# A change to a kernel

A Trainium2 kernel in raw Bass. Each change is traced through the code before it is run; then its result is given, and at the end why.

## The inputs

From the reference program:

~~~python
D_MODEL = 1024
BATCH = 1
SEQ = 1024
DEPTH = 1
N_MEM = 256
Q_BLOCK = 128
RMS_EPS = 1e-6
NEG_INF = -1e30
ROPE_THETA = 10000.0
POS_OFFSET_MAX = 1024
DIFF_HEADS = 8
DIFF_HALF_DIM = 32
DIFF_V_DIM = 2 * DIFF_HALF_DIM
DIFF_QK_WIDTH = DIFF_HEADS * 2 * DIFF_HALF_DIM
DIFF_WIDTH = DIFF_HEADS * DIFF_V_DIM
MLA_HEADS = 8
MLA_Q_RANK = 256
MLA_KV_RANK = 128
MLA_NOPE_DIM = 64
MLA_ROPE_DIM = 32
MLA_QK_DIM = MLA_NOPE_DIM + MLA_ROPE_DIM
MLA_V_DIM = 64
MLA_WIDTH = MLA_HEADS * MLA_V_DIM
MIX_WIDTH = DIFF_WIDTH + MLA_WIDTH
IN_SPLITS = (DIFF_QK_WIDTH,
             2 * DIFF_QK_WIDTH,
             2 * DIFF_QK_WIDTH + DIFF_WIDTH,
             2 * DIFF_QK_WIDTH + DIFF_WIDTH + MLA_Q_RANK,
             2 * DIFF_QK_WIDTH + DIFF_WIDTH + MLA_Q_RANK + MLA_KV_RANK)
IN_PROJ_WIDTH = IN_SPLITS[-1] + MLA_ROPE_DIM
MEM_HEADS = 4
MEM_HEAD_DIM = 128
MEM_WIDTH = MEM_HEADS * MEM_HEAD_DIM
N_GROUPS = 4
EXPERTS_PER_GROUP = 8
N_EXPERTS = N_GROUPS * EXPERTS_PER_GROUP
def setup_inputs(seed=0):
    out = dict(first_inputs(seed))
    for name, value in second_inputs(seed + 1).items():
        if name != "x":
            out[name + "_2"] = value
    return out
def setup_inputs(seed=0):
    import zlib
    import numpy as np
    out = dict(_drawn_inputs(seed))
    spreads = {}
    factors = {'diff_lambda_k2': 7.369,
     'norm_cross_g': 5.804,
     'norm_mem_g': 4.333,
     'b_group_router': 11.488,
     'b_expert_router': 3.342,
     'fox_q_gain_2': 7.179,
     'fox_k_gain_2': 8.0,
     'mlstm_i_bias_2': 200.0,
     'mlstm_h_gain_2': 4.057,
     'swa_q_gain_2': 8.0,
     'swa_k_gain_2': 8.0,
     'swa_sinks_2': 200.0,
     'rel_bias_2': 3.206}
    for name, (base, spread) in spreads.items():
        noise = np.random.default_rng([zlib.crc32(name.encode()), seed]).standard_normal(out[name].shape)
        drawn = base * np.exp(spread * noise) if base else spread * noise
        out[name] = jnp.asarray(drawn.astype(out[name].dtype))
    for name, factor in factors.items():
        out[name] = (out[name] * factor).astype(out[name].dtype)
    return out
~~~

## The kernel

This version passes the check below. Parts that the changes do not touch are left out, as marked.

~~~python
from contextlib import ExitStack
import numpy as np
import concourse.bass as bass
from concourse import mybir
F32 = mybir.dt.float32
F32R = mybir.dt.float32r
I32 = mybir.dt.int32
U32 = mybir.dt.uint32
ALU = mybir.AluOpType
ACT = mybir.ActivationFunctionType
AX = mybir.AxisListType.X
P = 128
S = 1024
D = 1024
ST = S // P
KD = D // P
HALF = 512
# ... lines 18 to 21 left out
DIFF_W = DIFF_HEADS * DIFF_V
MLA_HEADS, MLA_QR, MLA_KVR, NOPE, ROPE, MLA_V = 8, 256, 128, 64, 32, 64
MLA_QK = NOPE + ROPE
MLA_W = MLA_HEADS * MLA_V
# ... lines 26 to 29 left out
MEM_T, MEM_HEADS, MEM_HD = 256, 4, 128
MEM_W = MEM_HEADS * MEM_HD
# ... lines 32 to 41 left out
HD = 64
C_FQ, C_FF, C_CU, C_MQ, C_MI, C_MO, C_SQ = 0, 768, 772, 1540, 2308, 2316, 2572
C_FV, C_MV, C_SV, C_GATES = 512, 2052, 3212, 3340
D_FF = 2816
FFC = D_FF // P
HALF_FF = FFC // 2
HID_A11, HID_S1, HID_S2, HID_S3, HID_A12, HID_A22, HID_S4 = range(7)
WINDOW = 128
GATE_SLOTS = 130
# ... lines 51 to 78 left out
class Core:
    def __init__(self, nc, ctx, dram, out, scratch):
        self.nc, self.ctx, self.dram, self.out = nc, ctx, dram, out
# ... lines 82 to 84 left out
        self.banks = [[ctx.enter_context(nc.semaphore(f"bank{n}_{i}")) for i in range(SEMS)] for n in range(2)]
        self.bank, self.taken = 0, 0
        self.soft = {n: ctx.enter_context(nc.semaphore(n)) for n in (
            "rows_gathered0", "rows_gathered1", *(f"outputs_gathered{b}" for b in range(4)),
            *(f"spare_weights{s}" for s in range(RAW + RAW_DOWN)))}
        self.heads_in = [ctx.enter_context(nc.semaphore(f"first_mixer_heads_in{b}")) for b in range(2)]
        self.query_turns = ctx.enter_context(nc.semaphore("query_turns"))
        self.memory_in = ctx.enter_context(nc.semaphore("memory_rows_in"))
        self.memory_kv_in = [ctx.enter_context(nc.semaphore(f"memory_kv_in{n}")) for n in range(4)]
        self.memory_out_in = ctx.enter_context(nc.semaphore("memory_out_in"))
        self.memory_steps = {n: ctx.enter_context(nc.semaphore(f"memory_{n}")) for n in (
            "squares", "means", "roots", "rstds", "scales", "turns", "gained")}
        self.odd_rows_kept = ctx.enter_context(nc.semaphore("odd_rows_kept"))
        self.row_weights_in = [ctx.enter_context(nc.semaphore(f"row_weights_in{b}")) for b in range(2)]
        self.expert_highs = ctx.enter_context(nc.semaphore("expert_up_highs"))
# ... lines 100 to 105 stand in the diff
            self.down_parts = pair(self, "moe_down_ws", [P, 2 * D], overlaid)
        self.X = sb("X", [P, ST, D])
        self.x_spilled = ctx.enter_context(nc.semaphore("x_spilled"))
        self.x_reloaded = ctx.enter_context(nc.semaphore("x_reloaded"))
# ... lines 110 to 117 left out
        for e in ("dve", "act", "pool"):
            self.chains[e] = Chain(ctx.enter_context(nc.semaphore(f"{e}_own")))
# ... lines 120 to 185 left out
    steps(0, per_round, before=False, own=True)
# ... lines 187 to 190 left out
def norm_turn(k, phase, X, tiles, gain, HT, rows_out=None, rows_gain=None, save=None):
    nc = k.nc
    pairs = tiles // 2
    with k.phase() as ctx:
# ... lines 195 to 203 left out
        even_squares, odd_squares, mean_ready, root_ready, rstd_ready, scaled_ready, turns, stored, kept0, kept1, highs, lows0, lows1, passed = k.sems(
            phase, "even_squares odd_squares mean_ready root_ready rstd_ready scaled_ready turns stored kept0 kept1 highs lows0 lows1 passed")
        kept, lows = (kept0, kept1), (lows0, lows1)
# ... lines 207 to 310 left out
def project_rows(k, phase, w, n_chunks, src, kc, dest, scale=1.0, gain=None, tokens=S, low=None, column_scale=None):
    nc = k.nc
    to_dram = not isinstance(dest, tuple)
    with k.phase() as ctx:
        raw = [k.sb(f"{phase}_w{b}", [P, kc, P], ctx=ctx) for b in range(2)]
        paired = isinstance(src, tuple)
        weights = [pair(k, f"{phase}_ws{b}", [P, kc, P], ctx) for b in range(2)] if paired else raw
        stage = [k.sb(f"{phase}_stage{b}", [P, tokens], F32R if low is not None else F32, ctx) for b in range(2)]
        low_stage = [k.sb(f"{phase}_low{b}", [P, tokens], F32R, ctx) for b in range(2)] if low is not None else None
        acc = [k.ps(f"{phase}_acc{b}", [P, max(tokens, HALF)], ctx) for b in range(2)]
# ... lines 321 to 325 left out
        w_in0, w_in1, products, split, passed, evacuated, stored0, stored1, highs = k.sems(
            phase, "w_in0 w_in1 products split passed evacuated stored0 stored1 highs")
        stores = 1 if low is None else 2
        w_in, stored = (w_in0, w_in1), (stored0, stored1)
        block = ctx.enter_context(nc.Block())
        pairs, tail = n_chunks // 2, n_chunks % 2
        w_view = w.rearrange("(c p) n -> p c n", p=P)
        def chunks(engine, body, start=0):
# ... lines 334 to 454 left out
        weights = k.sb(f"{phase}_w", [P, kc, n_cols], ctx=ctx)
        tokens = [k.sb(f"{phase}_tokens{b}", [P, kc, P], ctx=ctx) for b in range(2)]
        acc = [k.ps(f"{phase}_acc{b}", [P, 2 * HALF], ctx) for b in range(2)]
        w_in, copied, products, evacuated, passed = k.sems(phase, "w_in copied products evacuated passed")
# ... lines 459 to 503 left out
def project_values(k, phase, loads, n_cols, src, places, spare=None):
# ... lines 505 to 509 left out
    with k.phase() as ctx:
        raw = spare if spare is not None else k.sb(f"{phase}_w", [P, 2, per, n_cols], ctx=ctx)
        w = pair(k, f"{phase}_ws", [P, KD, n_cols], ctx)
        acc = [k.ps(f"{phase}_acc{b}", [P, count, HALF], ctx) for b in range(2)]
        w_in0, w_in1, w_in2, w_in3, highs, lows, products, evacuated = k.sems(
            phase, "w_in0 w_in1 w_in2 w_in3 highs lows products evacuated")
        w_in = (w_in0, w_in1, w_in2, w_in3)
# ... lines 517 to 554 left out
def project_residual(k, phase, w, src, kc, split_src=False):
    nc = k.nc
    with k.phase() as ctx:
        raw = [k.sb(f"{phase}_w{b}", [P, kc, P], ctx=ctx) for b in range(2)]
# ... lines 559 to 562 left out
        weights = [pair(k, f"{phase}_ws{b}", [P, kc, P], ctx) for b in range(2)] if paired else raw
        rows = [k.sb(f"{phase}_rows{b}", [P, S], ctx=ctx) for b in range(2)]
        acc = [k.ps(f"{phase}_acc{b}", [P, S], ctx) for b in range(2)]
        turned = [k.ps(f"{phase}_turned{b}", [P, ST, P], ctx) for b in range(2)]
        w_in0, w_in1, products, split, src_split, passed, evacuated, turns, added = k.sems(
            phase, "w_in0 w_in1 products split src_split passed evacuated turns added")
        w_in = (w_in0, w_in1)
        block = ctx.enter_context(nc.Block())
        w_view = w.rearrange("(c p) n -> p c n", p=P)
# ... lines 572 to 638 left out
def first_tokens(k, H, vd):
    nc = k.nc
    with k.phase() as ctx:
        gain_rows = k.sb("gain_rows", [N_GAINS, P], ctx=ctx)
        raw = [k.sb(f"ft_w{c}", [P, DIFF_W], ctx=ctx) for c in range(6)]
# ... lines 644 to 651 left out
        acc = [k.ps(f"ft_acc{b}", [P, DIFF_W], ctx) for b in range(2)]
# ... lines 653 to 657 left out
        w_in, x_in = (w_in0, w_in1, w_in2, w_in3), (x_in0, x_in1, x_in2, x_in3)
# ... lines 659 to 661 left out
        w_view = k.dram["w_in"][0].rearrange("(c p) n -> p c n", p=P)
# ... lines 663 to 671 left out
        def _(sp):
# ... lines 673 to 677 left out
            def load_weight(c):
                if c >= 4:
                    sp.wait_ge(w_highs, c - 3)
                if c >= 6:
                    sp.wait_ge(w_lows, c - 5)
                sp.dma_start(raw[c % 6][:], w_view[:, c, COL_VD:COL_CQ]).then_inc(w_in[c % 4], 16)
# ... lines 684 to 862 left out
def first_rows(k, H, vm, heads):
    nc = k.nc
    N, N_LATENT, KPE, FIRST_DIFF, HEADS_BEHIND = 12, 3, 3, 4, 5
    scale = MLA_QK ** -0.5
    with k.phase() as ctx:
        raw = [k.sb(f"fr_w{b}", [P, KD, P], ctx=ctx) for b in range(2)]
        weights = [pair(k, f"fr_ws{b}", [P, KD, P], ctx) for b in range(2)]
# ... lines 870 to 887 left out
        acc = [k.ps(f"fr_acc{b}", [P, S], ctx) for b in range(2)]
# ... lines 889 to 898 left out
        w_view = k.dram["w_in"][0].rearrange("(c p) n -> p c n", p=P)
# ... lines 900 to 1194 left out
        for tiles, col, sources in ((dq[b], 0, (high, high, low)), (dk[b], DIFF_QK, (high, low, high))):
# ... lines 1196 to 1201 left out
def twin_attention(k, heads, vd, vm, mix):
    nc = k.nc
    N = DIFF_HEADS * ST
    with k.phase() as ctx:
# ... lines 1206 to 1218 left out
        products, shifted, diff_exps, latent_exps, weighed, mixed, turns, copied, values, inverted, scaled, first_highs, first_lows, latent_highs, latent_lows = k.sems(
# ... lines 1220 to 1308 left out
        def _(dve):
# ... lines 1310 to 1340 left out
            def scale_head(h, kind):
                m, out, col = (0, diff_out, 0) if kind == "diff" else (2, latent_out, DIFF_W)
# ... lines 1343 to 1403 left out
def mixed_queries(k, qt, mem_t, W, memory, w, factor, gain):
# ... lines 1405 to 1407 left out
    with k.phase() as ctx:
        raw = [qt[:, n, :] for n in range(4)]
# ... lines 1410 to 1424 left out
        acc = k.ps("mix_acc", [P, D], ctx)
# ... lines 1426 to 1436 left out
        w_in, x_in = (w_in0, w_in1, w_in2, w_in3), (x_in0, x_in1, x_in2, x_in3)
        block = ctx.enter_context(nc.Block())
        w_view = w.rearrange("(c p) n -> p c n", p=P)
# ... lines 1440 to 1738 left out
def first_mixer(k):
    with ExitStack() as ctx:
# ... lines 1741 to 1747 left out
        H = pair(k, "mix_h", [P, KD, S], ctx)
        first_tokens(k, H, vd)
        vm = k.sb("vm", [P, ST, MLA_W], ctx=ctx)
        heads = twin_heads(k, H)
        first_rows(k, H, vm, heads)
        twin_attention(k, heads, vd, vm, k.X)
def memory_tiles(k, qt, mem_t, gained, memory, logits):
# ... lines 1755 to 1757 left out
    with k.phase() as ctx:
        kv, mem, raw = memory_views(memory)
        km = k.sb("mem_k", [P, MEM_HEADS, MEM_T], ctx=ctx)
        vm = k.sb("mem_v", [P, MEM_T // P, MEM_W], ctx=ctx)
# ... lines 1762 to 1774 left out
        acc = k.ps("cross_acc", [P, D], ctx)
# ... lines 1776 to 2055 left out
        both, before = sb("both", [P, ST, E]), sb("before", [P, ST + 1, E])
# ... lines 2057 to 2222 left out
    N = len(SEQUENCE)
# ... lines 2224 to 2459 left out
def mixer_rows(k, HT, vm, biases, sinks, spare, raw):
    nc = k.nc
    H, B, W2 = 4, 32, 3 * P
    w_in = k.dram["w_in_2"][0]
# ... lines 2464 to 2469 left out
    N = len(chunks)
    N_NORMED = 9
    with k.phase() as ctx:
        weights = [pair(k, f"pr_ws{b}", [P, KD, P], ctx) for b in range(2)]
# ... lines 2474 to 2488 left out
        acc = [k.ps(f"pr_acc{b}", [P, S], ctx) for b in range(2)]
# ... lines 2490 to 2500 left out
        w_view = w_in.rearrange("(c p) n -> p c n", p=P)
# ... lines 2502 to 2514 left out
        def _(sp):
            def load(j):
                sp.wait_ge(lows, j - 1)
                col = chunks[j][1]
                sp.dma_start(raw[j % 2][:, :, :], w_view[:, :, col:col + P]).then_inc(w_loaded[j % 2], 16)
# ... lines 2520 to 2531 left out
                sp.dma_start(k.scratch["mlstm_row"], top).then_inc(row_stored, 16)
# ... lines 2533 to 2541 stand in the diff
                sp.dma_start(bias[:, n:n + 1], k.dram[name].rearrange("l h -> h l")).then_inc(bias_in, 16)
            sp.dma_start(rel[:], k.dram["rel_bias_2"]).then_inc(rel_in, 16)
            sp.dma_start(sinks[:], k.dram["swa_sinks_2"].broadcast_to([P, 8])).then_inc(wb_loaded, 16)
            for j in range(2, N):
                load(j)
                if j >= 3:
# ... lines 2548 to 2555 stand in the diff
            sp.wait_ge(stored0, 16 * len([j for j in range(1, N) if j % 2 == 0]))
            sp.wait_ge(stored1, 16 * len([j for j in range(1, N) if j % 2 == 1]))
        @block.gpsimd
        def _(pool):
            nc.gpsimd.memset(ones, 1.0).then_inc(cleared, 1)
            nc.gpsimd.memset(vm[:, :, :, HD:HD + 1], 1.0).then_inc(cleared, 1)
# ... lines 2562 to 2570 left out
        def _(pe):
# ... lines 2572 to 2589 left out
            def turn_window(h):
                pe.wait_ge(wb_made, 4)
                pe.wait_ge(wb_loaded, 16 * 9)
                if h == 0:
                    pe.wait_ge(wb_rows, 3)
# ... lines 2595 to 2601 stand in the diff
                for c in range(KD):
                    for h in range(2):
                        last = add_product(nc, acc[j % 2][:, h * HALF:(h + 1) * HALF], part(weights[j % 2], slice(None), c, slice(None)),
                                           part(HT, slice(None), c, slice(h * HALF, (h + 1) * HALF)), c == 0, c == KD - 1)
# ... lines 2606 to 2615 left out
        def _(act):
            def high_part(j):
# ... lines 2618 to 2620 left out
                nc.scalar.activation(weights[j % 2][0][:], raw[j % 2][:], ACT.Copy).then_inc(highs, 1)
# ... lines 2622 to 2668 left out
        def _(dve):
            link = k.own("dve", dve)
            v = nc.vector
            def low_part(j):
                dve.wait_ge(highs, j + 1)
                v.tensor_tensor(weights[j % 2][1][:], raw[j % 2][:], weights[j % 2][0][:], ALU.subtract).then_inc(lows, 1)
# ... lines 2675 to 2761 left out
def swiglu_up(k, hidden, HT, w_next, early, up_first):
    nc = k.nc
    RING, BANKS, LEAD, PART = 8, 8, 6, KD // 2
    GATE1, UPSUM, GATE2, SUM2, SUM4, SUM3, UP2 = range(7)
    with k.phase() as ctx:
        raw = [up_first, k.sb("up_raw1", [P, 2, KD, P], ctx=ctx)]
# ... lines 2768 to 2780 left out
        w_in, (out_a, out_s, out1) = (k.up_weights_in, w_in1), k.halves_out
# ... lines 2782 to 3005 left out
        def _(pool):
            pool.wait_ge(w_sums, 4)
            for f in range(1, FFC):
# ... lines 3009 to 3015 left out
                pool.wait_ge(w_sums, 4 * f + 2)
# ... lines 3017 to 3023 stand in the diff
    PRODUCTS = U * KD
    with k.phase() as ctx:
        raw = k.sb("ga_w", [P, KD, P], ctx=ctx)
        weights = [pair(k, f"ga_ws{b}", [P, KD, P], ctx) for b in range(2)]
# ... lines 3028 to 3047 left out
        (head_in0, head_in1, row_in0, row_in1, w_in, mo_in, conv_in, conv_stored, stored0, stored1, highs, lows, gate_products,
         evacuated, products, turns, copied, values, shifted, exps, masked, made, scaled, sunk, squared, meaned,
         rooted, normed, y_turns, y_copied, y_gained, conv_made) = k.sems(
            "ga", "head_in0 head_in1 row_in0 row_in1 w_in mo_in conv_in conv_stored stored0 stored1 highs lows gate_products "
            "evacuated products turns copied values shifted exps masked made scaled sunk squared meaned "
# ... lines 3053 to 3056 left out
        w_view = k.dram["w_in_2"][0].rearrange("(c p) n -> p c n", p=P)
# ... lines 3058 to 3063 stand in the diff
            width = S - t * P
# ... lines 3065 to 3086 left out
        def slot_of(product):
            return max(i for i in range(2 * GATE_SLOTS) if bounds[i] <= product) // 2
# ... lines 3089 to 3094 left out
        y_groups = [("fox", rows_a, fox_y, c, q, 35 + 2 * c + q, 1 + 2 * c) for c in range(2) for q in range(2)]
        y_groups += [("lstm", rows_b, ml_y, c, q, 71 + 2 * c + q, 4) for c in range(2) for q in range(2)]
        y_groups += [("window", (rows_a, rows_b)[c // 2], swa_y, c, q, 64 + 16 * (c + 1) + 2 + q, 8 + 2 * c + 2)
# ... lines 3098 to 3103 left out
        conv_load = {66: 0, 76: 1}
        conv_step = {68 + 10 * c + i: (c, i) for c in range(2) for i in range(5)}
# ... lines 3106 to 3111 stand in the diff
                h, b = g % 4 if g < 8 else g - 8, g % 2
                if g >= 2:
# ... lines 3114 to 3123 left out
                else:
                    at_k = 512 + h // 4 * HD
                    sources = ((q[0:HD, :], k.scratch["swa_qk"][h * HD:(h + 1) * HD, :]),
# ... lines 3127 to 3132 stand in the diff
                elif h == 1:
                    sp.wait_ge(values, 4 * ST)
                else:
                    sp.wait_ge(exps, (4 + h - 1) * ST)
                sp.dma_start(row[h % 2][:], k.scratch["mlstm_row"][h:h + 1, :].broadcast_to([P, S])).then_inc(row_in[h % 2], 16)
# ... lines 3138 to 3146 stand in the diff
                sp.wait_ge(evacuated, u + 1)
                sp.dma_start(k.scratch["gates"][at:at + P, u % 2 * HALF:(u % 2 + 1) * HALF], stage[u % 2][:]).then_inc(stored[u % 2], 16)
            def load_conv(c):
                if c == 0:
                    sp.wait_ge(values, 8 * ST)
                else:
                    sp.wait_ge(conv_made, 1)
                    sp.dma_start(k.scratch["conv"][0:P, :], conv_out).then_inc(conv_stored, 16)
# ... lines 3155 to 3161 stand in the diff
            sp.dma_start(ml_y[:, :, :], k.scratch["mo"].rearrange("(c p) s -> p c s", p=P)).then_inc(mo_in, 16)
            for s in range(END):
                if s in row_load:
                    load_row(row_load.index(s))
                for j in split_at.get(s, ()):
                    if j + 1 < U // 2:
                        load_weight(j + 1)
                for u in evac_at.get(s, ()):
                    store_gate(u)
                if s % ST == 0 and 1 <= s // ST < 15:
# ... lines 3172 to 3177 stand in the diff
            sp.wait_ge(conv_stored, 32)
            for b in range(2):
# ... lines 3180 to 3190 left out
        def _(pe):
# ... lines 3192 to 3214 left out
            def multiply(n):
# ... lines 3216 to 3219 left out
                col = g * HD if g < 4 else 4 * HD + (g - 8) // 4 * HD
# ... lines 3221 to 3223 left out
                last.then_inc(values, 1)
            def add_up(n):
# ... lines 3226 to 3233 left out
                last.then_inc(values, 1)
# ... lines 3235 to 3245 left out
            def gates(quantum):
                for x in range(bounds[quantum], bounds[quantum + 1]):
                    u, c = x // KD, x % KD
                    j = u // 2
                    if c == 0:
                        if u % 2 == 0:
                            pe.wait_ge(lows, j + 1)
                        if u >= 2:
                            pe.wait_ge(evacuated, u - 1)
                    last = add_product(nc, gate_ps[u % 2][:], part(weights[j % 2], slice(None), c, slice(None)),
# ... lines 3256 to 3269 stand in the diff
                        add_up(s - 1)
                    else:
                        multiply(s - 1)
                if s in y_at:
                    turn_rows(y_at[s])
# ... lines 3275 to 3284 stand in the diff
                    act.wait_ge(stored[u % 2], 16 * (u // 2))
                nc.scalar.activation(stage[u % 2][:], gate_ps[u % 2][:], ACT.Copy).then_inc(evacuated, 1)
            def copy_turned(n):
                act.wait_ge(turns, turned_count(n) + 1)
                act.wait_ge(values, n)
# ... lines 3290 to 3296 left out
            def sink_exponentials(g):
                act.wait_ge(shifted, (g + 1) * ST)
                nc.scalar.activation(sink_exp[:, g % 2, :], least[:, g % 2, :], ACT.Exp, bias=sinks[:, g - 8:g - 7]).then_inc(sunk, 1)
# ... lines 3300 to 3346 left out
        def _(dve):
# ... lines 3348 to 3354 stand in the diff
                dve.wait_ge(products, n + 1)
# ... lines 3356 to 3360 left out
                else:
                    bias, bound = biases[:, g - 8, 2 * P - width:2 * P], neg_sinks[:, g - 8:g - 7]
# ... lines 3363 to 3375 left out
            def weigh(n):
# ... lines 3377 to 3379 left out
                dve.wait_ge(values, g * ST)
# ... lines 3381 to 3383 left out
            def scale_head(g):
                dve.wait_ge(values, (g + 1) * ST)
# ... lines 3386 to 3399 left out
            def divide(g):
                h = g - 4
                dve.wait_ge(values, (g + 1) * ST)
# ... lines 3403 to 3450 left out
            for s in range(END + 1):
# ... lines 3452 to 3471 left out
                    gain_rows(y_at[s - 1])
# ... lines 3473 to 3479 stand in the diff
        y_pair = [part(HT, slice(None), b, slice(None)) for b in range(4)] + [part(pair(k, f"mb_y{b}", [P, S], ctx), slice(None)) for b in range(4, RING)]
        w_pair = [part(HT, slice(None), 4 + b, slice(None)) for b in range(4)] + [part(pair(k, f"mb_w{b}", [P, D], ctx), slice(None)) for b in range(4, RING)]
        spare = k.sb("mb_spare", [P, KD, S], ctx=ctx)
        gated_part = k.sb("mb_part", [P, S], ctx=ctx)
        raw = [spare[:, b, :] for b in range(4)]
        gate = [spare[:, 4 + b, :] for b in range(4)]
        out_ps = [k.ps(f"mb_out{b}", [P, S], ctx) for b in range(4)]
        (w_in0, w_in1, w_in2, w_in3, gate_in0, gate_in1, gate_in2, gate_in3, y_in, w_highs, w_lows, y_highs, y_lows,
         products, gates, gated, totals, next_in) = k.sems(
            "mb", "w_in0 w_in1 w_in2 w_in3 gate_in0 gate_in1 gate_in2 gate_in3 y_in w_highs w_lows y_highs y_lows "
            "products gates gated totals next_in")
        w_in, gate_in = (w_in0, w_in1, w_in2, w_in3), (gate_in0, gate_in1, gate_in2, gate_in3)
        block = ctx.enter_context(nc.Block())
        chunks = [(n, c) for n, branch in enumerate(branches) for c in range(branch[2])]
        first_chunk = [sum(branch[2] for branch in branches[0:n]) for n in range(NB)]
        last_step = [KD * (n + 1) - 1 for n, _ in chunks]
        split_before = {q: g for q, g in zip(range(2, len(chunks)), (1, 3, 5, 7, 9, 11, 17, 19))}
# ... lines 3497 to 3516 stand in the diff
            load_weight(3)
            load_gate(2)
            load_gate(3)
            sp.dma_start(conv_y[:, :, :], k.scratch["conv"].rearrange("(c p) s -> p c s", p=P)).then_inc(y_in, 16)
            for g in range(4, KD * NB):
                if g - 4 < len(chunks) - 4:
                    load_weight(g)
                load_gate(g)
                if g >= 2 * KD + 4 and g % 2 == 0 and (g - 2 * KD) // 2 - 2 < len(next_raw):
                    c = (g - 2 * KD) // 2 - 2
                    sp.wait_ge(y_lows, c + 1)
                    sp.dma_start(next_raw[c], next_view[:, c, :]).then_inc(next_in, 16)
            sp.wait_ge(next_in, 16 * len(next_raw))
        @block.tensor
        def _(pe):
            for n in range(NB):
                for i in range(KD):
# ... lines 3534 to 3536 left out
                    for c in range(branches[n][2]):
# ... lines 3538 to 3541 left out
                        for h in range(2):
                            last = add_product(nc, out_ps[g % 4][:, h * HALF:(h + 1) * HALF],
                                               part(w_pair[q % RING], slice(None), slice(i * P, (i + 1) * P)),
                                               part(y_pair[q % RING], slice(None), slice(h * HALF, (h + 1) * HALF)),
                                               c == 0, c == branches[n][2] - 1)
                    last.then_inc(products, 1)
        @block.scalar
# ... lines 3549 to 3558 stand in the diff
            high_parts(0)
            high_parts(1)
            for g in range(KD * NB):
                act.wait_ge(gate_in[g % 4], 16 * (g // 4 + 1))
                nc.scalar.activation(gate[g % 4], gate[g % 4], ACT.Sigmoid).then_inc(gates, 1)
# ... lines 3564 to 3567 left out
        def _(dve):
# ... lines 3569 to 3575 stand in the diff
            low_parts(0)
            low_parts(1)
            for g in range(KD * NB):
                n, i = g // KD, g % KD
                dve.wait_ge(products, g + 1)
                dve.wait_ge(gates, g + 1)
                if n == 0:
                    nc.vector.tensor_tensor(merged[:, i, :], gate[g % 4], out_ps[g % 4][:], ALU.mult).then_inc(gated, 1)
                else:
# ... lines 3585 to 3588 left out
                    nc.vector.tensor_tensor(merged[:, i, :], merged[:, i, :], gated_part[:], ALU.add).then_inc(totals, 1)
# ... lines 3590 to 3592 left out
def mixer_tokens(k, slots, weights, HT, v2, vm, x_rows, spare, first_raw, next_raw):
    nc = k.nc
    W = 5 * P
    with k.phase() as ctx:
        raw = [spare[2][:, 1, 0:W], *(tile[:] for tile in first_raw)]
# ... lines 3598 to 3604 left out
        acc = [k.ps(f"mt_acc{b}", [P, 2, HALF], ctx) for b in range(2)]
        (w_in0, w_in1, w_in2, w_in3, gain_in, w_highs, w_lows, added, squares, means, roots, normed, rstds, scales, turns, gained,
         highs, lows, products, left, kept, made, next_cleared) = k.sems(
            "mt", "w_in0 w_in1 w_in2 w_in3 gain_in w_highs w_lows added squares means roots normed rstds scales turns gained "
            "highs lows products left kept made next_cleared")
        w_in = (w_in0, w_in1, w_in2, w_in3)
# ... lines 3611 to 3618 left out
        def _(sp):
# ... lines 3620 to 3624 left out
            def load_next():
                w_view = k.dram["w_in_2"][0].rearrange("(c p) n -> p c n", p=P)
                sp.wait_ge(w_lows, KD)
                sp.dma_start(next_raw[1][:, :, :], w_view[:, :, 0:P]).then_inc(k.row_weights_in[1], 16)
                sp.wait_ge(next_cleared, 1)
                for n, col in enumerate((C_FF, C_MI, C_MI + 4)):
                    sp.dma_start(next_raw[0][:, :, 32 * n:32 * n + 4], w_view[:, :, col:col + 4]).then_inc(k.row_weights_in[0], 16)
# ... lines 3632 to 3646 left out
        def _(pool):
            for t in range(ST):
                if t == 4:
                    pool.wait_ge(w_lows, KD)
                    nc.gpsimd.memset(next_raw[0][:, :, :], 0.0).then_inc(next_cleared, 1)
# ... lines 3652 to 3820 left out
def merged_residual(k, merged, w, x_rows, gain, H, spare, up_first):
    nc = k.nc
    PART = 4
    with k.phase() as ctx:
        W = pair(k, "mr_ws", [P, KD, D], ctx)
        m_pair = [part(H, slice(None), slice(c, c + PART), slice(t * P, (t + 1) * P)) for t, c in ((ST - 1, 0), (ST - 1, PART), (ST - 2, 0))]
        raw, x_tile = spare[0:4], spare[0:3]
        junk, scaled = spare[4], spare[5:7]
        acc = [k.ps(f"mr_acc{n}", [P, D], ctx) for n in range(2)]
# ... lines 3830 to 3834 left out
        w_in, x_in, kept = (w_in0, w_in1, w_in2, w_in3), (x_in0, x_in1, x_in2), (kept0, kept1, kept2)
        block = ctx.enter_context(nc.Block())
        w_view = w.rearrange("(c p) n -> p c n", p=P)
# ... lines 3838 to 3944 left out
        def _(dve):
            link = k.own("dve", dve)
            def weight(c):
                dve.wait_ge(w_highs, c + 1)
# ... lines 3949 to 3966 left out
            def low_out(t):
                dve.wait_ge(highs, t + 1)
                nc.vector.tensor_tensor(H[1][:, :, tile_cols(t)], merged[:, :, tile_cols(t)], H[0][:, :, tile_cols(t)], ALU.subtract).then_inc(lows, 1)
# ... lines 3970 to 3979 left out
            def sum_pair(t):
                dve.wait_ge(lows, t + 1)
# ... lines 3982 to 4001 left out
def second_mixer(k, slots, weights, HT, up_first):
    nc = k.nc
    w_in = k.dram["w_in_2"][0]
    H = 4
    x_rows = k.scratch["x_rows"].rearrange("(t p) d -> p t d", p=P)
    with ExitStack() as ctx:
        fox_y = k.sb("fox_y", [P, 2, S], ctx=ctx)
        conv_y = up_first[:, :, :, :].rearrange("p m c n -> p m (c n)")
        ml_y = k.sb("ml_y", [P, 2, S], ctx=ctx)
        swa_y = k.sb("swa_y", [P, 4, S], ctx=ctx)
        with ExitStack() as inner:
# ... lines 4013 to 4015 left out
            v2 = k.sb("v2", [P, ST, 3 * P], ctx=inner)
            vm = k.sb("vm", [P, ST, H, HD + 1], ctx=inner)
            sinks = k.sb("sinks", [P, 8], ctx=inner)
            biases = conv_y[:, :, :].rearrange("p c (h n) -> p (c h) n", n=2 * P)
            with ExitStack() as projecting:
                with ExitStack() as overlaid:
                    first_raw = [k.sb(f"mt_w{b}", [P, 5 * P], ctx=overlaid) for b in range(1, 4)]
# ... lines 4023 to 4033 stand in the diff
    with k.phase() as ctx:
# ... lines 4035 to 4045 left out
def project_down(k, w, hidden_rows, saved, out, spare, early, kept):
    nc = k.nc
    C, RING, WAYS, EARLY, TILES = HALF_FF, 6, 4, 4, ST // 2
# ... lines 4049 to 4055 left out
    N = 7 * C
    with k.phase() as ctx:
        W = k.sb("down_blocks", [P, 4, C, HALF], ctx=ctx)
        raw = [k.sb(f"down_rows{b}", [P, HALF], ctx=ctx) for b in range(RING)]
        w_pair = [part(spare, slice(None), b, slice(0, HALF)) for b in range(RING)]
        h_pair = [part(spare, slice(None), b, slice(HALF, S)) for b in range(RING)]
        total = kept[:, :, :, :].rearrange("p m c n -> p (m c n)").rearrange("p (t n) -> p t n", n=HALF)
        acc = [[k.ps(f"down_acc{n}_{t}", [P, HALF], ctx) for t in range(TILES)] for n in range(2)]
        names = [f"w_in{b}" for b in range(WAYS)] + [f"h_in{b}" for b in range(RING)]
        arrived = k.sems("down", " ".join(names))
        w_in, h_in = arrived[0:WAYS], arrived[WAYS:]
        (x_in0, x_in1, w_highs, w_lows, h_highs, h_lows, sums, firsts, products, tiles_done, copied, added, stored) = k.sems(
# ... lines 4068 to 4070 left out
        w_view = w.rearrange("(i c p) (j n) -> p i j c n", p=P, c=C, n=HALF)
# ... lines 4072 to 4088 left out
        def _(sp):
            out_a, out_s, out1 = k.halves_out
            sp.wait_ge(out_a, 16 * C)
            for j in range(EARLY, N):
# ... lines 4093 to 4096 left out
                if j >= EARLY + RING:
                    sp.wait_ge(h_lows, j - RING + 1)
                sp.dma_start(raw[j % RING][:], hidden_rows[j * P:(j + 1) * P, :]).then_inc(h_in[j % RING], 16)
                if n in fresh:
# ... lines 4101 to 4104 left out
                    sp.dma_start(W[:, b, c, :], w_view[:, b // 2, b % 2, c, :]).then_inc(w_in[at % WAYS], 16)
# ... lines 4106 to 4114 left out
        def _(act):
# ... lines 4116 to 4120 left out
            for j in range(N):
                n, c = divmod(j, C)
                if j >= EARLY:
                    act.wait_ge(h_in[j % RING], 16 * len(range(j % RING if j % RING >= EARLY else j % RING + RING, j + 1, RING)))
# ... lines 4125 to 4227 left out
def program(nc, dram, out):
    with ExitStack() as ctx:
# ... lines 4230 to 4238 left out
        weights = k.sb("route_w", [P, 2, ST])
# ... lines 4240 to 4243 left out
        H = pair(k, "second_h", [P, KD, S], None)
# ... lines 4245 to 4247 left out
def build(nc, inputs):
    dram = {}
    for name, a in inputs.items():
        dram[name] = nc.dram_tensor(f"in_{name}_dram", a.shape, mybir.dt.from_np(a.dtype), kind="ExternalInput").ap()
# ... lines 4252 to 4262 left out
~~~

## The check

Each version is built for the chip and then run in the instruction-level simulator with its race detector on. The run must end, and the outputs must be finite and agree with the reference within bounds. A version can fail by a data race, a semaphore race, a deadlock, NaN or inf, wrong values, a read of memory that it has not written, or a refusal by the build. The simulator fills memory that was never written with NaN and refuses most reads of bytes that still belong to an earlier tile. The race detector takes semaphore waits and drains, with what follows from them, as order. Queue order serves between TensorE's matmuls and transposes, except in the row-tile case below; on another engine it does not order a compute instruction's write after an earlier compute instruction's read, whatever the distance. It also counts as data races, when nothing orders them, two engines on one PSUM bank and 32-partition quadrant, reads included; two matmuls from different row tiles of one tiling mode into one bank and quadrant; and two Pool instructions in which different Q7 cores both read or both write the same 16 partitions, the cores being counted from each operand's start partition. A wait on an engine's compute instruction covers its earlier compute instructions. Most reads of SBUF or PSUM bytes last written under another tensor's name are refused, padding included.

## Change 1, to the kernel above

~~~diff
--- before.py
+++ after.py
@@ -100,6 +100,8 @@
         self.expert_lows = ctx.enter_context(nc.semaphore("expert_up_lows"))
         self.up_weights_in = ctx.enter_context(nc.semaphore("up_weights_in"))
         self.halves_out = [ctx.enter_context(nc.semaphore(f"halves_out_{n}")) for n in ("first", "sums", "second")]
+        self.first_gate_in = ctx.enter_context(nc.semaphore("first_gate_in"))
+        self.branch_weights_in = [ctx.enter_context(nc.semaphore(f"branch_weights_in{b}")) for b in range(2)]
         self.raw_in = [ctx.enter_context(nc.semaphore(f"expert_weights_in{s}")) for s in range(RAW + RAW_DOWN)]
         with ExitStack() as overlaid:
             self.sb("x_first_half", [P, ST // 2, D], ctx=overlaid)
@@ -2533,9 +2535,10 @@
             def store_window():
                 sp.wait_ge(wb_rows, 3)
                 sp.dma_start(k.scratch["window_rows"], rows[:]).then_inc(wb_stored, 16)
+            def load_window(heads):
                 sp.wait_ge(wb_stored, 16)
                 view = k.scratch["window_rows"]
-                for h in range(8):
+                for h in heads:
                     skewed = bass.AP(view.tensor, view.offset + h * W2, [[1, P], [1, 2 * P]])
                     sp.dma_start(flipped[:, h, :], skewed).then_inc(wb_loaded, 16)
             for n, name in enumerate(("fox_f_bias_2", "mlstm_i_bias_2", "mlstm_f_bias_2")):
@@ -2548,8 +2551,12 @@
                     store(j - 2)
                 if j == 10:
                     store_window()
+                if 11 <= j < 14:
+                    load_window(range(3 * (j - 11), min(3 * (j - 10), 8)))
                 if j == 12:
                     store_rows()
+            sp.wait_ge(lows, N - 1)
+            sp.dma_start(raw[0][:, :, :], w_view[:, :, C_GATES:C_GATES + P]).then_inc(k.first_gate_in, 16)
             store(N - 2)
             store(N - 1)
             sp.wait_ge(row_stored, 16 * 5)
@@ -2595,7 +2602,15 @@
                 else:
                     pe.wait_ge(upright, h)
                 nc.tensor.matmul(window_ps[:], flip[:], flipped[:, 2 * h:2 * h + 2, :], start=True, stop=True).then_inc(wb_turns, 1)
-            for j in range(N):
+            for w_part, x_part in ((0, 0), (0, 1), (1, 0)):
+                pe.wait_ge(*((lows, 1) if w_part else (highs, 1)))
+                for c in range(KD):
+                    for h in range(2):
+                        last = nc.tensor.matmul(acc[0][:, h * HALF:(h + 1) * HALF], weights[0][w_part][:, c, :],
+                                                HT[x_part][:, c, h * HALF:(h + 1) * HALF],
+                                                start=(w_part + x_part + c == 0), stop=(w_part == 1 and c == KD - 1))
+            last.then_inc(products, 1)
+            for j in range(1, N):
                 pe.wait_ge(lows, j + 1)
                 if j >= 2:
                     pe.wait_ge(*left(j - 2))
@@ -3017,7 +3032,7 @@
                 nc.gpsimd.tensor_tensor(sums[2][:, :, :], block_of(f, 1), sums[1][:, :, :], ALU.subtract).then_inc(w_sums, 1)
                 pool.wait_ge(w_lows, turn(7 * (f - 1) + SUM3))
                 nc.gpsimd.tensor_tensor(sums[3][:, :, :], block_of(f, 0), block_of(f, 2), ALU.subtract).then_inc(w_sums, 1)
-def gated_attention(k, HT, v2, vm, biases, sinks, fox_y, ml_y, swa_y):
+def gated_attention(k, HT, v2, vm, biases, sinks, fox_y, ml_y, swa_y, first_gate):
     nc = k.nc
     HEADS, N = 4, SLOTS
     U = 2 * 4 * KD
@@ -3058,6 +3073,7 @@
         rows_a = k.X[:, 0:2, :].rearrange("p a (t n) -> p (a t) n", n=4 * HD)
         rows_b = k.X[:, 2:4, :].rearrange("p a (t n) -> p (a t) n", n=4 * HD)
         square_tile = k.sb("ga_squares", [P, ST, HD], ctx=ctx)
+        branch_raw = [vm[:, :, :, :].rearrange("p t h n -> p (t h n)")[:, c * D:(c + 1) * D] for c in range(2)]
         w_flat = swa_y[:, :, :].rearrange("p c s -> p (c s)")
         w, at = [], 0
         for t in range(ST):
@@ -3106,6 +3122,8 @@
         conv_u, conv_out, conv_b = (swa_y[:, c, :] for c in (1, 2, 3))
         row_load = (31, 33, 40, 48)
         END = N + 5
+        def raw_of(j):
+            return raw[:, :, :] if j else first_gate[:, :, :]
         @block.sync
         def _(sp):
             def load_head(g):
@@ -3127,6 +3145,10 @@
                                (keys[0:HD, :], k.scratch["swa_qk"][at_k:at_k + HD, :]))
                 for tile, source in sources:
                     sp.dma_start(tile, source).then_inc(head_in[b], 16)
+            def load_branches():
+                sp.wait_ge(values, 8 * ST)
+                for c in range(2):
+                    sp.dma_start(branch_raw[c], k.dram["w_fox_out_2"][0][c * P:(c + 1) * P, :]).then_inc(k.branch_weights_in[c], 16)
             def load_row(h):
                 if h == 0:
                     sp.wait_ge(shifted, 4 * ST)
@@ -3138,9 +3160,9 @@
             def load_weight(j):
                 i, n = j // 4, j % 4
                 col = C_GATES + n * D + i * P
-                if j:
+                if j >= 2:
                     sp.wait_ge(lows, j)
-                sp.dma_start(raw[:, :, :], w_view[:, :, col:col + P]).then_inc(w_in, 16)
+                sp.dma_start(raw_of(j), w_view[:, :, col:col + P]).then_inc(w_in, 16)
             def store_gate(u):
                 j = u // 2
                 at = j % 4 * D + j // 4 * P
@@ -3155,7 +3177,6 @@
                     sp.wait_ge(conv_stored, 16)
                 for tile, source in ((conv_u, c), (conv_b, 2 + c), (conv_out, 4 + c)):
                     sp.dma_start(tile, plain[source * P:(source + 1) * P, :]).then_inc(conv_in, 16)
-            load_weight(0)
             load_head(0)
             load_weight(1)
             load_head(1)
@@ -3172,6 +3193,8 @@
                     load_head(s // ST + 1)
                 if s in conv_load:
                     load_conv(conv_load[s])
+                if s == 70:
+                    load_branches()
                 if s == 84:
                     sp.wait_ge(conv_made, 2)
                     sp.dma_start(k.scratch["conv"][P:2 * P, :], conv_out).then_inc(conv_stored, 16)
@@ -3256,14 +3279,16 @@
                                        part(HT, slice(None), c, slice(u % 2 * HALF, (u % 2 + 1) * HALF)), c == 0, c == KD - 1)
                     if c == KD - 1:
                         last.then_inc(gate_products, 1)
+            for quantum in range(4):
+                gates(quantum)
             for s in range(END):
                 if s < N:
                     score(s)
-                if s < GATE_SLOTS:
+                if 2 <= s < GATE_SLOTS:
                     gates(2 * s)
                 if 1 <= s <= N and kind_of(s - 1) != "lstm":
                     turn_probs(s - 1)
-                if s < GATE_SLOTS:
+                if 2 <= s < GATE_SLOTS:
                     gates(2 * s + 1)
                 if 1 <= s <= N:
                     if kind_of(s - 1) == "lstm":
@@ -3275,10 +3300,10 @@
         @block.scalar
         def _(act):
             def high_part(j):
-                act.wait_ge(w_in, 16 * (j + 1))
+                act.wait_ge(*((w_in, 16 * j) if j else (k.first_gate_in, 16)))
                 if j >= 2:
                     act.wait_ge(gate_products, 2 * (j - 2) + 2)
-                nc.scalar.activation(weights[j % 2][0][:], raw[:], ACT.Copy).then_inc(highs, 1)
+                nc.scalar.activation(weights[j % 2][0][:], raw_of(j), ACT.Copy).then_inc(highs, 1)
             def leave(u):
                 act.wait_ge(gate_products, u + 1)
                 if u >= 2:
@@ -3348,7 +3373,7 @@
             link = k.own("dve", dve)
             def low_part(j):
                 dve.wait_ge(highs, j + 1)
-                nc.vector.tensor_tensor(weights[j % 2][1][:], raw[:], weights[j % 2][0][:], ALU.subtract).then_inc(lows, 1)
+                nc.vector.tensor_tensor(weights[j % 2][1][:], raw_of(j), weights[j % 2][0][:], ALU.subtract).then_inc(lows, 1)
             def shift(n):
                 g, t = n // ST, n % ST
                 width = chunks_of(n) * P
@@ -3473,7 +3498,7 @@
                 if s in conv_step:
                     convolve(*conv_step[s])
         k.chains["dve"].settle()
-def merge_branches(k, branches, merged, HT, w_next, next_raw):
+def merge_branches(k, branches, merged, HT, w_next, next_raw, first_raw):
     nc = k.nc
     RING, NB = 6, len(branches)
     with k.phase() as ctx:
@@ -3497,20 +3522,20 @@
         gates_view = k.scratch["gates"]
         conv_y = branches[-1][1]
         next_view = w_next.rearrange("(c p) n -> p c n", p=P)
+        def raw_of(q):
+            return raw[q % 4] if q >= 2 else first_raw[q]
         @block.sync
         def _(sp):
             def load_weight(q):
                 n, c = chunks[q]
                 if q >= 4:
                     sp.wait_ge(w_lows, q - 3)
-                sp.dma_start(raw[q % 4], k.dram[branches[n][0]][0][c * P:(c + 1) * P, :]).then_inc(w_in[q % 4], 16)
+                sp.dma_start(raw_of(q), k.dram[branches[n][0]][0][c * P:(c + 1) * P, :]).then_inc(w_in[q % 4], 16)
             def load_gate(g):
                 at = branches[g // KD][3] * D + g % KD * P
                 if g >= 4:
                     sp.wait_ge(gated, g - 3)
                 sp.dma_start(gate[g % 4], gates_view[at:at + P, :]).then_inc(gate_in[g % 4], 16)
-            load_weight(0)
-            load_weight(1)
             load_gate(0)
             load_weight(2)
             load_gate(1)
@@ -3549,10 +3574,15 @@
         def _(act):
             def high_parts(q):
                 n, c = chunks[q]
-                act.wait_ge(w_in[q % 4], 16 * (q // 4 + 1))
+                if q < 2:
+                    act.wait_ge(k.branch_weights_in[q], 16)
+                else:
+                    act.wait_ge(w_in[q % 4], 16 * (q // 4 if q % 4 < 2 else q // 4 + 1))
+                if q == 4:
+                    act.wait_ge(w_lows, 2)
                 if q >= RING:
                     act.wait_ge(products, last_step[q - RING] + 1)
-                nc.scalar.activation(w_pair[q % RING][0], raw[q % 4], ACT.Copy).then_inc(w_highs, 1)
+                nc.scalar.activation(w_pair[q % RING][0], raw_of(q), ACT.Copy).then_inc(w_highs, 1)
                 if n == NB - 1:
                     act.wait_ge(y_in, 16)
                 nc.scalar.activation(y_pair[q % RING][0], branches[n][1][:, c, :], ACT.Copy).then_inc(y_highs, 1)
@@ -3569,7 +3599,7 @@
             def low_parts(q):
                 n, c = chunks[q]
                 dve.wait_ge(w_highs, q + 1)
-                nc.vector.tensor_tensor(w_pair[q % RING][1], raw[q % 4], w_pair[q % RING][0], ALU.subtract).then_inc(w_lows, 1)
+                nc.vector.tensor_tensor(w_pair[q % RING][1], raw_of(q), w_pair[q % RING][0], ALU.subtract).then_inc(w_lows, 1)
                 dve.wait_ge(y_highs, q + 1)
                 nc.vector.tensor_tensor(y_pair[q % RING][1], branches[n][1][:, c, :], y_pair[q % RING][0],
                                         ALU.subtract).then_inc(y_lows, 1)
@@ -4023,11 +4053,12 @@
                 raw = [k.sb(f"pr_w{b}", [P, KD, P], ctx=projecting) for b in range(2)]
                 mixer_tokens(k, slots, weights, HT, v2, vm, x_rows, (fox_y, conv_y, ml_y, swa_y), first_raw, raw)
                 mixer_rows(k, HT, vm, biases, sinks, (fox_y, ml_y, swa_y), raw)
-            gated_attention(k, HT, v2, vm, biases, sinks, fox_y, ml_y, swa_y)
+            gated_attention(k, HT, v2, vm, biases, sinks, fox_y, ml_y, swa_y, raw[0])
+        branch_raw = [vm[:, :, :, :].rearrange("p t h n -> p (t h n)")[:, c * D:(c + 1) * D] for c in range(2)]
         spare = [y[:, c, :] for y, chunks in ((fox_y, 2), (ml_y, 2), (swa_y, 4)) for c in range(chunks)]
         w_merge = k.dram["w_merge_out_2"][0]
         merge_branches(k, [("w_fox_out_2", fox_y, 2, 0), ("w_mlstm_out_2", ml_y, 2, 2), ("w_swa_out_2", swa_y, 4, 3),
-                           ("w_conv_out_2", conv_y, 2, 1)], k.X, HT, w_merge, spare[0:4])
+                           ("w_conv_out_2", conv_y, 2, 1)], k.X, HT, w_merge, spare[0:4], branch_raw)
         merged_residual(k, k.X, w_merge, x_rows, k.gain("ffn_norm_2"), HT, spare, up_first)
 def store(k, view, tile):
     nc = k.nc
~~~

### Trace

1. Hunks in order.
 - Core: new semaphores `first_gate_in` and `branch_weights_in[0..1]`.
 - mixer_rows, SP: the `flipped` loads are split over j = 11, 12, 13. The first gate weight is DMAed into `raw[0]`, which is `pr_w0`.
 - mixer_rows, PE: chunk 0 is written out into `acc[0]` as three products.
 - gated_attention: new `first_gate` argument, `branch_raw` views of `vm`, `raw_of`, `load_branches`. `load_weight` waits only from j = 2, and `load_weight(0)` is gone.
 - gated_attention, PE: quanta 0 to 3 come before the slots. ACT and DVE read `raw_of(j)`, and the `w_in` counts shift.
 - merge_branches: chunks 0 and 1 come from `first_raw`, with new counts and a `w_lows` wait at q = 4.
 - second_mixer: passes `raw[0]`, then `branch_raw` built on `vm`.

2. Window loads. `range(3 * (j - 11), min(3 * (j - 10), 8))` gives 0-2, 3-5, 6-7, eight loads in all. With `sinks` that is 9 increments of 16, which meets `wb_loaded, 16 * 9`. Each call waits `wb_stored, 16`, and the store is issued at j = 10. The calls of `turn_window` are left out, so whether PE asks for 144 before chunk 11's products, which `store(11)` needs, cannot be read here. Nothing printed shows a cycle.

3. First gate load. `sp.wait_ge(lows, N - 1)` must cover the last even chunk, the last reader of `raw[0]`. Column widths suggest one gate chunk plus 4 + 6 + 4 + 2 + 5 = 22, so N = 22 and the last even chunk is 20. Its low part makes lows 21 = N - 1. The last high part on `raw[0]` lies before that through `dve.wait_ge(highs, j + 1)`. This write is ordered, though the chunk list itself is left out. The DMA increments `first_gate_in`, and SP does not wait on that before the phase ends.

4. Chunk 0 on PE. The passes are (0,0), (0,1) on `highs, 1`, then (1,0) on `lows, 1`. Start is true only for pass 0, c = 0, once in each half's bank. Stop comes at pass 2, c = 7. The three terms are high·high, high·low and low·high. `last.then_inc(products, 1)` keeps the count, and the loop resumes at j = 1. This closes.

5. Gate counts. `load_weight(1)` is the first to increment `w_in`. `high_part(1)` waits 16, `high_part(2)` waits 32, and load 2 waits `lows, 2`. Four early quanta at about two products each (512 over 260) lie in u = 0, so they need only `lows, 1`. Slots 0 and 1 skip quanta 0 to 3 and slot 2 begins with quantum 4, so none is lost or repeated.

6. Do `first_gate` and `ga_w` have separate bytes? `load_weight(1)` no longer waits for `lows, 1`, so the change rests on that. `raw = [k.sb(f"pr_w{b}", [P, KD, P], ctx=projecting) ...]` is allocated inside `projecting`, after `overlaid` has closed. At that moment `inner` holds `v2`, `vm`, `sinks` and whatever lines 4013-4015 hold. The call `gated_attention(..., raw[0])` is indented outside `with ExitStack() as projecting`, so both `pr_w` tensors are released. The live set is then what it was just before `pr_w0` was placed. The first allocation of the new phase is `raw = k.sb("ga_w", [P, KD, P], ctx=ctx)`, 4096 bytes per partition, the same size. From the same free space an allocator that reuses released bytes gives the same address. The code relies on such reuse: `mixer_tokens` waits `w_lows, KD` before writing `next_raw`, which protects the `mt_w` tiles lying under `pr_w`. So `ga_w` lies on `pr_w0`.

7. Consequence in time. SP ends mixer_rows with a DMA into `pr_w0`. In the next phase it runs `load_head(0)` and then `load_weight(1)`, which has j = 1 and hence no wait, and writes `ga_w`, the same bytes. SP has not waited for `first_gate_in`. The Trainium skill's DMA page says that DMAs through one engine or queue are not ordered; only a wait on the completion semaphore orders them. Also, `high_part(0)` on ACT waits `(k.first_gate_in, 16)` and reads `first_gate[:, :, :]`, and `low_part(0)` on DVE waits `highs, 1` and reads it again. Neither is ordered with the DMA of column block 1 into those bytes. Before the change, `if j: sp.wait_ge(lows, j)` held load 1 back until both reads were done; that guard is now gone for j = 1.

8. Could a left-out line order them? `load_weight(1)` stands after `load_head(0)`, whose `if g >= 2` branch is not taken. The waits after the allocation of `first_gate` in mixer_rows include `stored0`, `stored1` and `row_stored`, none of which covers the reads of the new phase. A phase boundary could at most order engines; it would not order the reads of the new phase against a DMA issued in that same phase. Those reads and the load are all in gated_attention's block.

9. Branch weights in `vm`. `load_branches` waits `values, 8 * ST` = 64. Heads 0-3 are fox and 4-7 are the mLSTM, and windows take columns of `v2` from 4 * HD on, so the reads of `vm` should be over. `vm` is 8 * 4 * 65 * 4 = 8320 bytes, and the two views take 8192. At s = 70 the wait repeats what `load_conv(0)` asks at s = 66, so it adds no cycle.

10. After `inner` closes, merge_branches reuses `vm`. If `v2` (12288 bytes) begins the region, `vm` covers offsets 12288 to 20608. The y pairs take 0 to 16384, so `mb_y5` low lies on `branch_raw[0]`, and `mb_w4` high, at 16384 to 20480, lies on `branch_raw[1]`. The write of `w_pair[4][0]` comes after `act.wait_ge(w_lows, 2)`, which covers both low reads. The write of `y_pair[5][1]` on DVE comes after `w_highs, 6`, which ACT reaches only past that wait. `mb_w5` begins where the views end. This reuse is guarded. It also shows the stack-like layout that step 6 relies on.

11. Merge counts. For q = 4 the wait is 16 on `w_in[0]`, whose first load is now q = 4; q = 8 waits 32; q = 6 waits 32 on `w_in[2]`. `load_weight(4)` waits `w_lows, 1`. All are reachable.

12. Weighing. The conflict on `pr_w0` and `ga_w` stands on any schedule: a DMA write with no wait against ACT and DVE reads. If the DMA landed first, the read would also meet bytes under another name, and otherwise wrong gate weights could result. The missing order is the more basic fault and should be reported first. The remaining doubt is the allocator, whose code is left out. The forecast is a data race early in gated_attention.

Verdict before the run: it fails with a data race (chance of passing: 12 in 100).

### Result

The version failed with a data race.

~~~text
RaceCondition: Single-core race (core 0)
WRITE(ga_w) without proper synchronization with prior op READ(pr_w0) which is DVE instruction #1499, but this WRITE is only synchronized with DVE instructions through #1497. The current op is SDMA packets on HWDGE queue of SP (qSPDynamicHW) engines 0,1,2,3,4,5,6,7,8,9,10,11,12,13,14,15 (#462 on engine 0).
Prior Instruction I-21608 : DVE TensorTensor wait:S[bank0_10]>=1 out=[dt.float32r@ga_ws0_low_set:[[1024, 128], [1, 1024]]] in=[dt.float32@pr_w0_set:[[1024, 128], [1, 1024]], dt.float32r@ga_ws0_high_set:[[1024, 128], [1, 1024]]] op=AluOpType.subtract  update:S[bank0_11]++1
Current Instruction I-17241 :  SP DMACopy out=[dt.float32@ga_w_set:[[1024, 128], [128, 8], [1, 128]]] in=[dt.float32@in_w_in_2_dram_set+4364:[[7436, 128], [951808, 8], [1, 128]]] queue=qSPDynamicHW mode=Copy oob_is_err=True cce_op=AluOpType.bypass single_packet=False ant_dge_precooked=True  update:S[bank0_4]+=16
~~~

## Trying a fix

Steps 6 and 7 found it: offset 4364 is 3340 + 1024, column block 1, and DVE #1499 is `low_part(0)`, raising `lows` (bank0_11). Restoring `if j:` supplies that wait, which also covers the ACT read and `first_gate_in`; separate storage would cost space.

~~~diff
--- before.py
+++ after.py
@@ -3161,5 +3161,5 @@
                 i, n = j // 4, j % 4
                 col = C_GATES + n * D + i * P
-                if j >= 2:
+                if j:
                     sp.wait_ge(lows, j)
                 sp.dma_start(raw_of(j), w_view[:, :, col:col + P]).then_inc(w_in, 16)
~~~

`lows` at 1 follows `highs` at 1, which follows `first_gate_in` at 16, so load 1 comes after the earlier DMA and both reads. Block 0 is still fetched in `mixer_rows`. The wait stood there before the change, and `low_part(0)` needs nothing from load 1, so a deadlock is unlikely. No count or space changes. The remaining risk is a later fault in the branch views on `vm`, whose neighbours are partly left out. Chance of passing: 83 in 100.

The patched version passed the check.

The run confirms that waiting for `lows` at 1 before load 1 ends the reported race; the patched version was not run on a chip. The patch cures the fault. It gives up issuing load 1, and `load_head(1)` behind it on SP, before block 0 is split. The forecast's fear for the branch views did not come true in the check. No printed line shows another place to mend.

## Why change 1 failed

The rule that decides is the check's demand that waits or drains, with what follows from them, order a DMA write against an engine's read of the same bytes, whatever names they carry. Before the change `if j:` gave that order. A chip can be harmed (not run): nothing holds load 1 behind the reads, so the first gate weights can be overwritten or mixed.

The trace in hindsight. Step 7 decided it, on step 6's overlap, which was inferred from an unseen allocator; the message confirms it.

Step 7 is false in "SP ends mixer_rows with a DMA into `pr_w0`": `store(N - 2)`, `store(N - 1)` and waits follow it. Step 8's "allocation of `first_gate` in mixer_rows" is false: `raw` is allocated in `second_mixer`. Step 10's "`mb_w5` begins where the views end" is false on its own layout: the views end at 20480, where `mb_w4`'s low part begins, and `mb_w5` begins at 24576.

Steps 2, 3, 5 and 10 leaned on left-out lines. The patched version keeps those parts, which settles their doubts for the check only. The DMA against ACT pair of step 7 is not named by the message; the restored wait orders it.

To carry over. When a first load moves into a tile whose context closes before the tile is read, check whether the next phase's buffer can reuse those bytes before dropping the wait that kept the second load behind the first block's readers. A different tensor name does not show different memory.
